# A change to a kernel

A Trainium2 kernel in raw Bass. Each change is traced through the code before it is run; then its result is given, and at the end why.

## The inputs

From the reference program:

~~~python
D_MODEL = 1024
BATCH = 1
SEQ = 256
DEPTH = 1
DEC_BATCH = 1
DEC_SEQ = 1024
PAST_LEN = 128
HEAD_DIM = 64
MIX_WIDTH = D_MODEL
ATTN_WIDTH = MIX_WIDTH // 2
GMLP_WIDTH = MIX_WIDTH - ATTN_WIDTH
N_ATTN_HEADS = ATTN_WIDTH // HEAD_DIM
N_GMLP_GROUPS = GMLP_WIDTH // HEAD_DIM
IN_PROJ_WIDTH = 3 * ATTN_WIDTH + 2 * GMLP_WIDTH
GMLP_CHUNK = 128
DILATED_BRANCHES = ((128, 1), (512, 4), (2048, 16))
ATTN_BLOCK = 64
N_REL_BUCKETS = 32
REL_MAX_DISTANCE = 1024
N_EXPERTS = 16
EC_CAPACITY_FACTOR = 2
D_FF_EXPERT = 2816
DEEPNORM_ALPHA = (2 * DEPTH) ** 0.25
DEEPNORM_BETA = (8 * DEPTH) ** -0.25
LN_EPS = 1e-5
kernel_name = 'hybrid_dilated_attn_gmlp_ec_moe_encoder'
_drawn_inputs = setup_inputs
def setup_inputs(seed: int = 0) -> dict:
    key = jax.random.key(seed)
    ks = jax.random.split(key, 20)
    f32 = jnp.float32
    nrm = lambda k, shape, s: jax.random.normal(k, shape, f32) * s
    return {
        'x_prompt': nrm(ks[0], (BATCH, SEQ, D_MODEL), 1.0),
        'x_sample': nrm(ks[1], (DEC_BATCH, DEC_SEQ, D_MODEL), 1.0),
        'rel_bias_table': nrm(ks[2], (N_REL_BUCKETS, N_ATTN_HEADS), 0.5),
        'w_in': nrm(ks[3], (DEPTH, D_MODEL, IN_PROJ_WIDTH), D_MODEL ** -0.5),
        'b_in': nrm(ks[4], (DEPTH, IN_PROJ_WIDTH), 0.02),
        'gmlp_ln_g': 1.0 + nrm(ks[5], (DEPTH, GMLP_WIDTH), 0.02),
        'gmlp_ln_b': nrm(ks[6], (DEPTH, GMLP_WIDTH), 0.02),
        'gmlp_w_s': nrm(ks[7], (DEPTH, N_GMLP_GROUPS, GMLP_CHUNK, GMLP_CHUNK), GMLP_CHUNK ** -0.5),
        'gmlp_b_s': 1.0 + nrm(ks[8], (DEPTH, N_GMLP_GROUPS, GMLP_CHUNK), 0.02),
        'w_out': nrm(ks[9], (DEPTH, MIX_WIDTH, D_MODEL), MIX_WIDTH ** -0.5 * DEEPNORM_BETA),
        'ln1_g': 1.0 + nrm(ks[10], (DEPTH, D_MODEL), 0.02),
        'ln1_b': nrm(ks[11], (DEPTH, D_MODEL), 0.02),
        'w_router': nrm(ks[12], (DEPTH, D_MODEL, N_EXPERTS), D_MODEL ** -0.5),
        'w_gate': nrm(ks[13], (DEPTH, N_EXPERTS, D_MODEL, D_FF_EXPERT), D_MODEL ** -0.5),
        'w_up': nrm(ks[14], (DEPTH, N_EXPERTS, D_MODEL, D_FF_EXPERT), D_MODEL ** -0.5),
        'w_down': nrm(ks[15], (DEPTH, N_EXPERTS, D_FF_EXPERT, D_MODEL), D_FF_EXPERT ** -0.5 * DEEPNORM_BETA),
        'ln2_g': 1.0 + nrm(ks[16], (DEPTH, D_MODEL), 0.02),
        'ln2_b': nrm(ks[17], (DEPTH, D_MODEL), 0.02),
    }
def setup_inputs(seed=0):
    import zlib
    import numpy as np
    out = dict(_drawn_inputs(seed))
    spreads = {}
    factors = {'b_in': 4.726,
     'gmlp_ln_g': 28.297,
     'gmlp_ln_b': 29.089,
     'gmlp_b_s': 32.613,
     'ln1_b': 2.676,
     'ln2_g': 8.137,
     'ln2_b': 8.21,
     'rel_bias_table': 5.874,
     'ln1_g': 2.688}
    for name, (base, spread) in spreads.items():
        noise = np.random.default_rng([zlib.crc32(name.encode()), seed]).standard_normal(out[name].shape)
        drawn = base * np.exp(spread * noise) if base else spread * noise
        out[name] = __import__('jax').numpy.asarray(drawn.astype(out[name].dtype))
    for name, factor in factors.items():
        out[name] = (out[name] * factor).astype(out[name].dtype)
    return out
~~~

## The kernel

This version passes the check below. Parts that the changes do not touch are left out, as marked.

~~~python
import math
from contextlib import ExitStack
import numpy as np
import concourse.bass as bass
from concourse import mybir
F32 = mybir.dt.float32
F32R = mybir.dt.float32r
U32 = mybir.dt.uint32
ALU = mybir.AluOpType
ACT = mybir.ActivationFunctionType
AX_X = mybir.AxisListType.X
P = 128
D = 1024
KT = D // P
L_PROMPT, L_SAMPLE = 256, 1024
TOKENS = L_PROMPT + L_SAMPLE
TILES = TOKENS // P
PT = L_PROMPT // P
HEADS, HD = 8, 64
AW = HEADS * HD
E_IN = 5 * AW
EXPERTS, FF = 16, 2816
FT = FF // P
CAP_P, CAP_S = 2 * L_PROMPT // EXPERTS, 2 * L_SAMPLE // EXPERTS
SLOTS = CAP_S + CAP_P
ALPHA = 2.0 ** 0.25
EPS = 1e-5
N_BUCKETS, MAX_DIST = 32, 1024
REL = 2 * L_SAMPLE
BIAS_W = L_SAMPLE - P + L_SAMPLE
MASKED = -1e30
CHUNK = 512
CHUNKS = [(c, min(CHUNK, FF - c)) for c in range(0, FF, CHUNK)]
NC = len(CHUNKS)
GU_UNITS = 44
UNITS = GU_UNITS + FT
RING = 20
SPLIT = 6
W_COLS = 256
UW = 1024
QUARTER = 256
FIN_RING = 4
def chunk_of(u):
    c = min(u // 8, NC - 1)
    nk = UW // CHUNKS[c][1]
    pair = (u - 8 * c) // 2
    return c, range(nk * pair, nk * pair + nk), u % 2
BATCH_ENDS = [11, 23, 35, 43, 55, 65]
NB = len(BATCH_ENDS)
FIRST_OF_BATCH = {end - (end - ([-1] + BATCH_ENDS)[i]) + 1: i for i, end in enumerate(BATCH_ENDS)}
CHUNK_END = [8 * c + 7 for c in range(NC - 1)] + [GU_UNITS - 1]
SHORT_BATCH = [min(i for i, b in enumerate(BATCH_ENDS) if b >= end) for end in CHUNK_END]
TURN_AT = [19, 27, 31, 39, 47, 51]
XS_TURN_AT = 55
LAST_SHORT_AT = 60
FIRST_UNITS = 5
FIN_AT = [16, 20, 25, 29, 34, 38, 43, 47, 52, 56]
def relative_rows():
    rel = (L_SAMPLE - 1) - np.arange(REL)
    half = N_BUCKETS // 2
    n = np.abs(rel)
    max_exact = half // 2
    large = max_exact + (np.log(np.maximum(n, 1) / max_exact) / np.log(MAX_DIST / max_exact)
                         * (half - max_exact)).astype(np.int32)
    bucket = np.where(rel > 0, half, 0) + np.where(n < max_exact, n, np.minimum(large, half - 1))
    count = sum(((n <= w // 2) & (n % d == 0)).astype(np.int64) for w, d in ((128, 1), (512, 4), (2048, 16)))
    rows = np.zeros((N_BUCKETS + 1, REL), np.float32)
    rows[bucket, np.arange(REL)] = 1.0
    rows[N_BUCKETS] = np.where(count > 0, np.log(np.maximum(count, 1)), MASKED)
    return rows
def build(nc, a, outs):
# ... lines 72 to 74 left out
    x1_d = nc.dram_tensor("x1_rows", (TOKENS, D), F32, kind="Internal").ap()
    acc_d = nc.dram_tensor("acc_rows", (TOKENS, D), F32, kind="Internal").ap()
    rel_d = nc.dram_tensor("rel_bias", (HEADS, REL), F32, kind="Internal").ap()
    def token_rows(prompt, sample, t):
        return prompt[0, t * P:(t + 1) * P, :] if t < PT else sample[0, (t - PT) * P:(t - PT + 1) * P, :]
    with ExitStack() as ctx:
        def sem(name):
            return ctx.enter_context(nc.semaphore(name))
        psum = ctx.enter_context(nc.psum_tensor("banks", [P, 8, 512], F32))
        HI, LO = 0, 1
        def place(name, start, *shape, dt=F32):
            with ExitStack() as alone:
                if start:
                    alone.enter_context(nc.sbuf_tensor(name + "_below", [P, start], F32))
                return alone.enter_context(nc.sbuf_tensor(name, [P, *shape], dt))[(slice(None),) * (1 + len(shape))]
# ... lines 90 to 109 left out
        def q_tile(et):
            return qT_first[:, et, :] if et < 3 else qT_last[:, 0, :]
# ... lines 112 to 136 left out
        top_val, top_idx, top_idf = top[:, 0, :], top[:, 1, :].bitcast(U32), top[:, 2, :]
# ... lines 138 to 140 left out
        idx = place("idx", 52896, 3, EXPERTS)[:, :, :].bitcast(U32)
# ... lines 142 to 158 left out
        ln2_g, ln2_b = ln2[:, 0, :], ln2[:, 1, :]
        rows_p = place("last_rows_short", 50112, QUARTER)
        fin = [place(f"fin{i}", at, D) for i, at in enumerate((43712, 46784, 51392, 45760))]
# ... lines 162 to 165 left out
        id4 = place("quarter_rows", 17408, P)
# ... lines 167 to 169 left out
        ident = place("ident", 52480, P)
# ... lines 171 to 209 left out
        s_top, s_topT, s_idx_long, s_idx = sem("top_ready"), sem("topT_done"), sem("idx_long_ready"), sem("idx_ready")
# ... lines 211 to 214 left out
        s_hT, s_hh, s_hp, s_hid = sem("hT_done"), sem("hT_high"), sem("hT_short"), sem("hT_low")
        s_gath, s_gath_p = sem("gathered"), sem("gathered_short")
        s_xsT, s_xsTp, s_xsH, s_xsL, s_xsP = sem("xsT_done"), sem("xsT_short_done"), sem("xs_high"), sem("xs_low"), sem("xs_short")
        s_ys, s_scat = sem("ys_ready"), sem("scattered")
        s_acc = [sem(f"acc_in{i}") for i in range(FIN_RING)]
        s_fst, s_frs, s_norm, s_fin = sem("fin_stats_done"), sem("fin_rstd"), sem("normalised"), sem("fin_ready")
        s_ln2, s_out = sem("ln2_in"), [sem(f"out_stored{i}") for i in range(FIN_RING)]
        s_rows15, s_res15, s_lfin = sem("last_rows_in"), sem("last_rows_out"), sem("last_ready")
        AHEAD = 2
        jobs = []
        for t in range(TILES + AHEAD):
            if t < TILES:
                jobs += [("xT", (t, i), "dve") for i in range(2)]
# ... lines 228 to 231 left out
        CH = [(0, 512), (512, 512), (1024, 256)]
        BLOCKS = [("gv", 4 * AW), ("gu", 3 * AW), ("v", 2 * AW), ("k", AW), ("q", 0)]
        WUNITS = [(name, half, c + half * W_COLS) for name, c in BLOCKS for half in range(AW // W_COLS)]
# ... lines 235 to 253 left out
        NU = len(units)
        glen = (L_PROMPT, L_SAMPLE)
        HU = NU // HEADS
        PIECES = [(0, L_PROMPT), (L_PROMPT, L_SAMPLE)]
        HIGH_STEPS = [(what, piece) for piece in range(2) for what in ("k again", "q", "k")]
        LOW_STEPS = [(what, piece) for piece in range(2) for what in ("q", "k")]
        gtile = (0, PT)
        def tile_at(i):
            return (i + PT) % TILES
        def pair(e, c):
            first = (7 * e + c) % 3 * 2
            return first, first + 1
        def short_bank(e, c):
            return 6 + (7 * e + c) % 2
        def xs_banks(e):
            return *pair(e - 1, NC - 2), pair(e - 1, NC - 1)[1], short_bank(e - 1, NC - 1)
        block = ctx.enter_context(nc.Block())
        def unit_src(e, u):
            if u < GU_UNITS:
                c, ks, kind = chunk_of(u)
                c0, n = CHUNKS[c]
                return (w_gate, w_up)[kind][e, ks[0] * P:(ks[-1] + 1) * P, c0:c0 + n].rearrange("(k p) f -> p k f", p=P)
            return w_down[e, (u - GU_UNITS) * P:(u - GU_UNITS + 1) * P, :]
        def unit_dst(n):
            if n % UNITS < GU_UNITS:
                return raw[:, n % RING, :].rearrange("p (k f) -> p k f", k=len(chunk_of(n % UNITS)[1]))
            return raw[:, n % RING, :]
        @block.sync
        def _(sp):
            def load_win(n):
                if n >= 2:
                    sp.wait_ge(s_wl, n - 1)
                c = WUNITS[n][2]
                sp.dma_start(win_raw[:, n % 2], w_in[:, c:c + W_COLS].rearrange("(k p) f -> p k f", p=P)).then_inc(s_win[n % 2], 16)
# ... lines 288 to 313 left out
            def load_relT(h):
                if h >= 2:
                    sp.wait_ge(s_scored, 10 * (h - 1))
                src = bass.AP(tensor=rel_d.tensor, offset=h * REL, ap=[[1, P], [1, BIAS_W]])
                sp.dma_start(relT[:, h % 2, :], src).then_inc(s_relT[h % 2], 16)
# ... lines 319 to 324 left out
            def load_x(t):
                if t >= 2:
                    sp.wait_ge(s_res, t - 1)
                sp.dma_start(x_again[:, t % 2], token_rows(a["x_prompt"], a["x_sample"], tile_at(t))).then_inc(s_xa[t % 2], 16)
# ... lines 329 to 344 left out
                sp.wait_ge(s_x1st[i], 32 * (TILES // 2))
            for u in range(RING):
                if u == 12:
                    sp.wait_ge(s_x1T, TILES)
                if u == 14:
                    sp.wait_ge(s_log, TILES)
                if u == 16:
                    sp.wait_ge(s_idx, 1)
                sp.dma_start(unit_dst(u), unit_src(0, u)).then_inc(s_unit_in[u], 16)
            for i, name in enumerate(("ln2_g", "ln2_b")):
                sp.dma_start(ln2[:, i, :], a[name][0:1, :].to_broadcast([P, D])).then_inc(s_ln2, 16)
            for n in range(RING, EXPERTS * UNITS):
                e, u = divmod(n - RING, UNITS)
# ... lines 358 to 361 left out
        def _(pe):
# ... lines 363 to 365 left out
            def job(name):
                n = jn[0]
                assert jobs[n][0] == name
                if n >= 8:
                    eng, c = jobs[n - 8][2], freed[n - 8]
                    if c > waited[eng]:
                        pe.wait_ge(s_free[eng], c)
                        waited[eng] = c
                jn[0] += 1
                return psum[:, n % 8, :], jobs[n][1]
            def three_parts(out, w_of, x_of, first, last_one):
                for n, (wp, xp) in enumerate(((HI, HI), (HI, LO), (LO, HI))):
                    last = nc.tensor.matmul(out, w_of(wp), x_of(xp), start=first and n == 0, stop=last_one and n == 2)
                return last
            def turn_x(t):
                pe.wait_ge(s_x[t], 16)
                for i in range(2):
                    bank, _ = job("xT")
                    for k in range(4):
                        last = nc.tensor.transpose(bank[:, k * P:(k + 1) * P], x_rows[:, t, (4 * i + k) * P:(4 * i + k + 1) * P], ident)
                    last.then_inc(s_job, 1)
            def rows_unit(name, w, t):
                bank, _ = job(name)
                for k in range(KT):
                    last = three_parts(bank[:, 0:W_COLS], lambda p: x_parts[:, p, k, t * P:(t + 1) * P],
                                       lambda p: w[:, p, k, :], k == 0, k == KT - 1)
                last.then_inc(s_job, 1)
# ... lines 393 to 498 left out
            def x1_transposes(t):
                pe.wait_ge(s_x1, t + 1)
                for k in range(KT):
                    last = nc.tensor.transpose(psum[:, 6 + k // 4, k % 4 * P:(k % 4 + 1) * P], x1[:, t % 2, k * P:(k + 1) * P], ident)
                last.then_inc(s_x1T, 1)
            def logit_parts(t):
                pe.wait_ge(s_x1Tc, t + 1)
                if t >= 1:
                    pe.wait_ge(s_affTc, t)
                for j in range(2):
                    for g in range(4):
                        last = nc.tensor.matmul(psum[32 * g:32 * g + 32, 1, 0:P], wr[:, 2 * g + j, :], x1T[:, t % 2, 2 * g + j, :],
                                                start=j == 0, stop=j == 1)
                last.then_inc(s_lp, 1)
            def logits(t):
                pe.wait_ge(s_lpc, t + 1)
                nc.tensor.matmul(psum[:, 1, 0:EXPERTS], lpart, addup, start=True, stop=True).then_inc(s_log, 1)
            def aff_transpose(t):
                pe.wait_ge(s_aff, t + 1)
                if t >= 1:
                    pe.wait_ge(s_affTc, t)
                nc.tensor.transpose(psum[:, 1, 0:P], aff[:, t % 2, :], ident).then_inc(s_affT, 1)
            for t in range(TILES + 1):
                if t < TILES:
# ... lines 523 to 530 left out
                    x1_transposes(t - 1)
                if t >= 1:
                    logit_parts(t - 1)
            logits(TILES - 1)
            aff_transpose(TILES - 1)
            pe.wait_ge(s_top, 1)
            nc.tensor.transpose(psum[:, 0, 0:80], top_val[0:80, :], ident[0:80, 0:80])
            nc.tensor.transpose(psum[:, 1, 0:80], top_idf[0:80, :], ident[0:80, 0:80])
            nc.tensor.transpose(psum[:, 2, 0:80], id4[0:80, :], ident[0:80, 0:80]).then_inc(s_topT, 1)
            def xs_transposes(e):
                banks = xs_banks(e)
                pe.wait_ge(s_gath, 16 * (e + 1))
                for k in range(KT):
                    last = nc.tensor.transpose(psum[:, banks[k // 4], k % 4 * P:(k % 4 + 1) * P], xs[:, k * P:(k + 1) * P], ident)
                last.then_inc(s_xsT, 1)
                if e % 4 == 0:
                    pe.wait_ge(s_gath_p, 16 * (e // 4 + 1))
                    for k in range(KT):
                        last = nc.tensor.transpose(psum[:, banks[2 + k // 4], k % 4 * P:(k % 4 + 1) * P], xs_p[:, k * P:(k + 1) * P], ident)
                    last.then_inc(s_xsTp, 1)
            pe.wait_ge(s_idx, 1)
            xs_transposes(0)
            def gate_up(e, u):
                c, ks, kind = chunk_of(u)
                n, slot, C = CHUNKS[c][1], (e * UNITS + u) % SPLIT, e * NC + c
                if c == NC - 1 and kind == 0:
                    return
                if ks[0] == 0 and (kind == 0 or c == NC - 1):
                    if c == 2 and e:
                        pe.wait_ge(s_ys, e)
                    elif c != 2 and C >= 3:
                        pe.wait_ge(s_hid, C - 2 if c > 2 else C - 1)
                        pe.wait_ge(s_hp, C - 2 if c > 2 else C - 1)
                both = c == NC - 1
                out = psum[:, pair(e, c)[0], :].rearrange("p (j f) -> p j f", j=2) if both else psum[:, pair(e, c)[kind], 0:n]
                for i, k in enumerate(ks):
                    w_hi, w_lo = (w_parts[:, part, slot - 1:slot + 1, i * n:(i + 1) * n] if both else w_parts[:, part, slot, i * n:(i + 1) * n]
                                  for part in (HI, LO))
                    nc.tensor.matmul(out, xs_parts[:, HI, k, :], w_hi, start=k == 0, stop=False)
                    nc.tensor.matmul(out, xs_parts[:, LO, k, :], w_hi, start=False, stop=False)
                    last = nc.tensor.matmul(out, xs_parts[:, HI, k, :], w_lo, start=False, stop=k == KT - 1)
                last.then_inc(s_unit, 2 if both else 1)
            def short_gate_up(e, end):
                first = BATCH_ENDS[BATCH_ENDS.index(end) - 1] + 1 if end != BATCH_ENDS[0] else 0
                if first == 0:
                    pe.wait_ge(s_xsP, e // 4 + 1)
                for u in range(first, end + 1, 2):
# ... lines 578 to 581 left out
                    elif ks[0] == 0 and c != 1 and e * NC + c >= 2:
                        pe.wait_ge(s_mul_p, e * NC + c - 1 if c else e * NC)
                    for i, k in enumerate(ks):
                        for g in range(4):
# ... lines 586 to 590 left out
            def hidden_transposes(e, c):
                C, n = e * NC + c, CHUNKS[c][1]
                gate_bank, up_bank = pair(e, c)
                pe.wait_ge(s_mul, C + 1)
                pe.wait_ge(s_mul_p, C + 1)
                for i in range(n // P):
                    nc.tensor.transpose(psum[:, gate_bank, i * P:(i + 1) * P], hid[:, c % 2, i * P:(i + 1) * P], ident)
                nc.tensor.transpose(psum[0:n // 4, up_bank, 0:P], hid_p[:, c % 2, 0:n // 4], ident).then_inc(s_hT, 1)
            def down(e, f):
                slot = (e * UNITS + GU_UNITS + f) % SPLIT
# ... lines 601 to 611 left out
            def short_down(e, end):
                first = BATCH_ENDS[BATCH_ENDS.index(end) - 1] + 1 - GU_UNITS
                if first == 0:
                    pe.wait_ge(s_mul_p, e * NC + NC - 1)
                pe.wait_ge(s_hp, e * NC + (end - GU_UNITS) // 4 + 1)
                for f in range(first, end - GU_UNITS + 1):
                    for g in range(4):
                        last = nc.tensor.matmul(psum[32 * g:32 * g + 32, short_bank(e, NC), 0:QUARTER], h_short[:, f, :],
                                                raw[:, (e * UNITS + GU_UNITS + f) % RING, g * QUARTER:(g + 1) * QUARTER],
                                                start=f == 0, stop=f == FT - 1)
                last.then_inc(s_raw, 1)
            for e in range(EXPERTS):
                pe.wait_ge(s_xsL, 2 * (e + 1))
                for u in range(UNITS):
                    pe.wait_ge(s_lo, e * UNITS + u + 1)
                    if u < GU_UNITS:
                        gate_up(e, u)
                    else:
                        down(e, u - GU_UNITS)
                    if u in TURN_AT:
                        hidden_transposes(e, TURN_AT.index(u))
                    if u == XS_TURN_AT and e < EXPERTS - 1:
                        pe.wait_ge(s_hid, e * NC + NC - 1)
                        pe.wait_ge(s_hp, e * NC + (NC if (e + 1) % 4 == 0 else NC - 1))
                        pe.wait_ge(s_mul_p, e * NC + NC)
                        xs_transposes(e + 1)
# ... lines 638 to 644 left out
        def _(act):
            act.dma_start(rowb, a["b_in"][0:1, 4 * AW:5 * AW].to_broadcast([P, AW])).then_inc(s_rowb, 16)
            act.dma_start(table[0:N_BUCKETS, :], a["rel_bias_table"]).then_inc(s_rel_in, 16)
            def split_win(u):
                act.wait_ge(s_win[u % 2], 16 * (u // 2 + 1))
                if u >= 2:
                    act.wait_ge(s_job, unit_jobs[u - 2])
                nc.scalar.copy(win_parts[:, HI, u % 2], win_raw[:, u % 2]).then_inc(s_wh, 1)
# ... lines 653 to 697 left out
            def split_high(step):
                h, (what, piece) = step // len(HIGH_STEPS), HIGH_STEPS[step % len(HIGH_STEPS)]
                c0, cn = PIECES[piece]
                here, cols = slice(HD * (h % 2), HD * (h % 2) + HD), slice(c0, c0 + cn)
                there = slice(HD - HD * (h % 2), 2 * HD - HD * (h % 2))
                if h >= 2 and step % len(HIGH_STEPS) == 0:
                    act.wait_ge(s_qk, HU * (h - 1))
                src = (q_tile(h // 2) if what == "q" else kT[:, h // 2, :])[here, cols]
                dst = (q_parts if what == "q" else k_high)[there if what == "k again" else here, h % 2, cols]
                nc.scalar.copy(dst, src).then_inc(s_sh, 1)
# ... lines 708 to 711 left out
            for n in range(NU + 3):
# ... lines 713 to 723 left out
                if n < NU:
                    L = glen[units[n][1]]
# ... lines 726 to 730 left out
            def cat_copy(t):
                if t >= 2:
                    act.wait_ge(s_mix, t - 1)
                tokens = slice(tile_at(t) * P, (tile_at(t) + 1) * P)
                nc.scalar.copy(catT[:, HI, t % 2, 0:4], attT[:, :, tokens])
                nc.scalar.copy(catT[:, HI, t % 2, 4:8], gmT[:, :, tokens]).then_inc(s_ch, 1)
# ... lines 737 to 760 left out
                    nc.scalar.mul(ax1[:, m % 2], x1[:, m % 2], ALPHA).then_inc(s_ax1, 1)
                    act.wait_ge(s_x1T, m + 1)
                    if m >= 2:
                        act.wait_ge(s_lp, m - 1)
                    nc.scalar.copy(x1T[:, m % 2], psum[:, 6:8, :].rearrange("p b (k c) -> p (b k) c", c=P)).then_inc(s_x1Tc, 1)
            def xs_copy(e):
                act.wait_ge(s_xsT, e + 1)
                banks = xs_banks(e)
                for b in range(2):
                    nc.scalar.copy(xs_parts[:, HI, 4 * b:4 * b + 4, :], psum[:, banks[b], :].rearrange("p (k c) -> p k c", k=4)).then_inc(s_xsH, 1)
                if e % 4 == 0:
                    act.wait_ge(s_xsTp, e // 4 + 1)
                    for b in range(2):
                        last = nc.scalar.copy(xs_short[:, 4 * b:4 * b + 4, :], psum[:, banks[2 + b], :].rearrange("p (k c) -> p k c", k=4))
                    last.then_inc(s_xsP, 1)
            def silu(e, c):
                n = CHUNKS[c][1]
                act.wait_ge(s_unit, e * UNITS + CHUNK_END[c] + 1)
                if e * NC + c >= 2:
                    act.wait_ge(s_mul, e * NC + c - 1)
                nc.scalar.activation(sg[:, c % 2, 0:n], psum[:, pair(e, c)[0], 0:n], ACT.Silu).then_inc(s_silu, 1)
            def silu_short(e, c):
                n4 = CHUNKS[c][1] // 4
                act.wait_ge(s_raw, e * NB + SHORT_BATCH[c] + 1)
                if e * NC + c >= 2:
                    act.wait_ge(s_mul_p, e * NC + c - 1)
                nc.scalar.activation(sg_p[:, c % 2, 0:n4], psum[:, short_bank(e, c), 0:n4], ACT.Silu).then_inc(s_silu_p, 1)
            def hidden_high(e, c):
                f0, nf = CHUNKS[c][0] // P, CHUNKS[c][1] // P
                gate_bank, up_bank = pair(e, c)
                act.wait_ge(s_hT, e * NC + c + 1)
                nc.scalar.copy(h_parts[:, HI, f0:f0 + nf, :], psum[:, gate_bank, 0:nf * P].rearrange("p (f s) -> p f s", s=P)).then_inc(s_hh, 1)
                if nf == 4:
                    nc.scalar.copy(h_short[:, f0:f0 + 4, :],
                                   psum[:, up_bank, 0:P].rearrange("p (f s) -> p f s", s=CAP_P)).then_inc(s_hp, 1)
                else:
                    quarters = psum[0:64, up_bank, 0:P].rearrange("p (f i s) -> p f i s", i=2, s=CAP_P)
                    nc.scalar.copy(h_short[0:64, f0:f0 + 2, :], quarters[:, :, 0, :])
                    nc.scalar.copy(h_short[64:P, f0:f0 + 2, :], quarters[:, :, 1, :]).then_inc(s_hp, 1)
            def ys_rows(e):
                act.wait_ge(s_unit, e * UNITS + UNITS)
                if e:
                    act.wait_ge(s_scat, e * 32)
                for half in range(2):
                    nc.scalar.activation(ys[:, 512 * half:512 * half + 512], psum[:, pair(e, NC)[half], :], ACT.Copy, scale=gates[:, 0, e:e + 1])
            def ys_short(e):
                act.wait_ge(s_raw, e * NB + NB)
                nc.scalar.activation(ys_p, psum[:, short_bank(e, NC), 0:QUARTER], ACT.Copy, scale=gates[:, 1, e:e + 1]).then_inc(s_ys, 1)
            def normalise(i):
                act.wait_ge(s_frs, i + 1)
                nc.scalar.activation(fin[i % FIN_RING], fin[i % FIN_RING], ACT.Identity,
                                     bias=nmr[:, i:i + 1], scale=rstd[:, i:i + 1]).then_inc(s_norm, 1)
            def store(i):
                act.wait_ge(s_fin, i + 1)
                act.dma_start(token_rows(out_prompt, out_sample, i), fin[i % FIN_RING]).then_inc(s_out[i % FIN_RING], 16)
            def unit_high(n):
                act.wait_ge(s_unit_in[n % RING], 16 * (n // RING + 1))
                if n >= SPLIT:
                    act.wait_ge(s_unit, n - SPLIT + 1)
                nc.scalar.copy(w_parts[:, HI, n % SPLIT, :], raw[:, n % RING, :]).then_inc(s_hi, 1)
# ... lines 821 to 847 left out
        def _(dve):
            chain = [0]
            def link(ins):
                chain[0] += 1
                ins.then_inc(s_dch, 1)
                dve.wait_ge(s_dch, chain[0])
            nc.vector.memset(table[N_BUCKETS:N_BUCKETS + 1, :], 1.0).then_inc(s_table1, 1)
            def gmlp_stats(t):
                dve.wait_ge(s_gelu, TILES + t + 1)
                if t:
                    dve.wait_ge(s_stat, t)
                link(nc.vector.bn_stats(stats[:, 0, :], vn[:, t, :]))
                nc.vector.bn_aggr(mv[:, t, :], stats[:, 0, :]).then_inc(s_stat, 1)
            def gmlp_norm(t):
                dve.wait_ge(s_rstd, t + 1)
                link(nc.vector.scalar_tensor_tensor(vn[:, t, :], vn[:, t, :], mv[:, t, 0:1], gln_g, ALU.subtract, ALU.mult))
                nc.vector.scalar_tensor_tensor(vn[:, t, :], vn[:, t, :], rstd[:, t:t + 1], gln_b, ALU.mult, ALU.add).then_inc(s_vn, 1)
            def low(out, whole, high):
                return nc.vector.tensor_tensor(out, whole, high.bitcast(F32), ALU.subtract)
            def split_win(u):
                dve.wait_ge(s_wh, u + 1)
                low(win_parts[:, LO, u % 2], win_raw[:, u % 2], win_parts[:, HI, u % 2]).then_inc(s_wl, 1)
# ... lines 870 to 922 left out
            def split_low(step):
                h, (what, piece) = step // len(LOW_STEPS), LOW_STEPS[step % len(LOW_STEPS)]
                c0, cn = PIECES[piece]
                here, cols = slice(HD * (h % 2), HD * (h % 2) + HD), slice(c0, c0 + cn)
                there = slice(HD - HD * (h % 2), 2 * HD - HD * (h % 2))
                dve.wait_ge(s_sh, len(HIGH_STEPS) * h + HIGH_STEPS.index((what, piece)) + 1)
                if what == "q":
                    low(q_parts[there, h % 2, cols], q_tile(h // 2)[here, cols], q_parts[here, h % 2, cols]).then_inc(s_sl, 1)
                else:
                    low(k_low[here, h % 2, cols], kT[here, h // 2, cols], k_high[here, h % 2, cols]).then_inc(s_sl, 1)
# ... lines 933 to 938 left out
            for n in range(NU + 7):
# ... lines 940 to 942 left out
                if n < NU:
                    h, g, qt = units[n]
                    L = glen[g]
# ... lines 946 to 971 left out
            def cat_low(t):
                dve.wait_ge(s_ch, t + 1)
                tokens = slice(tile_at(t) * P, (tile_at(t) + 1) * P)
                low(catT[:, LO, t % 2, 0:4], attT[:, :, tokens], catT[:, HI, t % 2, 0:4])
                low(catT[:, LO, t % 2, 4:8], gmT[:, :, tokens], catT[:, HI, t % 2, 4:8]).then_inc(s_catTc, 1)
# ... lines 977 to 1000 left out
            def link_res(ins, t):
                ins.then_inc(s_res, 1)
                dve.wait_ge(s_res, t + 1)
            def soft_max(t):
                dve.wait_ge(s_log, t + 1)
                if t:
                    dve.wait_ge(s_smx, t)
                link(nc.vector.reduce_max(lmx, psum[:, 1, 0:EXPERTS], AX_X))
                nc.vector.tensor_scalar(smx[:, t % 2:t % 2 + 1], lmx, -1.0, None, ALU.mult).then_inc(s_smx, 1)
            def soft_norm(t):
                dve.wait_ge(s_sexp, t + 1)
                if t >= 2:
                    dve.wait_ge(s_affT, t - 1)
                dve.wait_ge(s_aff, t) if t else dve.wait_ge(s_att, NU)
                link(nc.vector.reciprocal(rden[:, 0:1], ssum[:, t % 2:t % 2 + 1]))
                nc.vector.tensor_scalar(aff[:, t % 2, 0:EXPERTS], aff_e[:, t % 2], rden[:, 0:1], None, ALU.mult).then_inc(s_aff, 1)
            def aff_copy(t):
                dve.wait_ge(s_affT, t + 1)
                half, col = divmod(t, 4)
                dst = aff_a[32 * half:32 * half + EXPERTS, col * P:(col + 1) * P]
                nc.vector.tensor_copy(dst, psum[0:EXPERTS, 1, 0:P]).then_inc(s_affTc, 1)
            dve.wait_ge(s_ln1, 48)
            link(nc.vector.tensor_tensor(addup, ident[:, 0:EXPERTS], ident[:, 32:32 + EXPERTS], ALU.add))
            link(nc.vector.tensor_tensor(addup, addup, ident[:, 64:64 + EXPERTS], ALU.add))
            nc.vector.tensor_tensor(addup, addup, ident[:, 96:96 + EXPERTS], ALU.add).then_inc(s_addup, 1)
            cat_low(0)
            for k in range(KT):
# ... lines 1028 to 1030 left out
                low(wout_lo[:, k, :], wout[:, k, :], wout_hi[:, k, :]).then_inc(s_ol, 1)
            dve.wait_ge(s_ol, KT)
            link(nc.vector.memset(aff, 0.0))
            link(nc.vector.memset(top[0:80], 0.0))
            link(nc.vector.memset(aff_a[0:80, :], -1.0))
            lists = (aff_a, aff_b)
            def top_round(i, rows):
                cur, nxt = lists[i % 2], lists[(i + 1) % 2]
                v8 = top_val[0:rows, 8 * i:8 * i + 8]
                link(nc.vector.max(v8, cur[0:rows, :]))
                nc.vector.max_index(top_idx[0:rows, 8 * i:8 * i + 8], v8, cur[0:rows, :])
                link(nc.vector.match_replace(nxt[0:rows, :], v8, cur[0:rows, :], -1.0))
            LONG = TILES - PT
# ... lines 1044 to 1060 left out
            aff_copy(TILES - 1)
            for i in range(9, 12):
                top_round(i, 48)
            dve.wait_ge(s_affTc, TILES)
            for i in range(12, CAP_S // 8):
                top_round(i, 80)
            link(nc.vector.memset(id4[0:80, :], 0.0))
            link(nc.vector.tensor_copy(top_idf[0:80, :], top_idx[0:80, :]))
            mine = slice(CAP_S - CAP_P, CAP_S)
            for g in range(4):
                if g < 3:
                    nc.vector.tensor_copy(top_val[64:80, 32 * g:32 * g + 32], top_val[64:80, mine])
                nc.vector.tensor_scalar(id4[64:80, 32 * g:32 * g + 32], top_idf[64:80, mine], 4.0, float(g), ALU.mult, ALU.add)
            nc.vector.tensor_copy(top_idf[64:80, 0:CAP_P], top_idf[64:80, mine])
            v1, i1, v2, i2 = top_val[0:EXPERTS, :], top_idf[0:EXPERTS, :], second[0:EXPERTS, 0, :], second[0:EXPERTS, 1, :]
            won = first_wins[0:EXPERTS, :]
            nc.vector.tensor_scalar(i2, top_idf[32:48, ::-1], float(L_PROMPT + L_SAMPLE // 2), None, ALU.add)
            nc.vector.tensor_scalar(i1, i1, float(L_PROMPT), None, ALU.add)
            link(nc.vector.tensor_copy(v2, top_val[32:48, ::-1]))
            nc.vector.tensor_tensor(won, v1, v2, ALU.is_ge)
            link(nc.vector.tensor_tensor(i1, i1, i2, ALU.subtract))
            nc.vector.tensor_tensor(v1, v1, v2, ALU.max)
            link(nc.vector.tensor_tensor(i1, i1, won, ALU.mult))
            nc.vector.tensor_tensor(i1, i1, i2, ALU.add).then_inc(s_top, 1)
            dve.wait_ge(s_topT, 1)
            nc.vector.tensor_copy(idx[:, 0, :], psum[:, 1, 0:EXPERTS]).then_inc(s_idx_long, 1)
            nc.vector.tensor_copy(idx[:, 1, :], psum[:, 1, 64:64 + EXPERTS])
            for g in range(2):
                nc.vector.tensor_copy(gates[:, g, :], psum[:, 0, 64 * g:64 * g + EXPERTS])
            nc.vector.tensor_copy(idx[:, 2, :], psum[:, 2, 64:80])
            for g in range(4):
                nc.vector.tensor_scalar(idx_four[32 * g:32 * g + 32, :], psum[32 * g:32 * g + 32, 2, 64 + g:80:4], -float(g), 0.25,
                                        ALU.add, ALU.mult)
            nc.vector.tensor_scalar(out_idx[:, 0:1], psum[:, 1, EXPERTS - 1:EXPERTS], -float(L_PROMPT), None, ALU.add).then_inc(s_idx, 1)
            def xs_low(e):
                for b in range(2):
                    ks = slice(4 * b, 4 * b + 4)
                    dve.wait_ge(s_xsH, 2 * e + b + 1)
                    low(xs_parts[:, LO, ks, :], psum[:, xs_banks(e)[b], :].rearrange("p (k c) -> p k c", k=4), xs_parts[:, HI, ks, :]).then_inc(s_xsL, 1)
            def hidden(e, c):
                n = CHUNKS[c][1]
                dve.wait_ge(s_silu, e * NC + c + 1)
                dve.wait_ge(s_unit, e * UNITS + CHUNK_END[c] + 1)
                if e * NC + c >= 2:
                    dve.wait_ge(s_hT, e * NC + c - 1)
                up = psum[:, pair(e, c)[0], n:2 * n] if c == NC - 1 else psum[:, pair(e, c)[1], 0:n]
                nc.vector.tensor_tensor(hid[:, c % 2, 0:n], sg[:, c % 2, 0:n], up, ALU.mult).then_inc(s_mul, 1)
            def hidden_short(e, c):
                n4 = CHUNKS[c][1] // 4
                dve.wait_ge(s_silu_p, e * NC + c + 1)
                if e * NC + c >= 2:
                    dve.wait_ge(s_hT, e * NC + c - 1)
                nc.vector.tensor_tensor(hid_p[:, c % 2, 0:n4], sg_p[:, c % 2, 0:n4], psum[:, short_bank(e, c), n4:2 * n4], ALU.mult).then_inc(s_mul_p, 1)
            def hidden_low(e, c):
                f0, nf = CHUNKS[c][0] // P, CHUNKS[c][1] // P
                dve.wait_ge(s_hh, e * NC + c + 1)
                low(h_parts[:, LO, f0:f0 + nf, :], psum[:, pair(e, c)[0], 0:nf * P].rearrange("p (f s) -> p f s", s=P),
                    h_parts[:, HI, f0:f0 + nf, :]).then_inc(s_hid, 1)
            def final_stats(i):
                t = fin[i % FIN_RING]
                dve.wait_ge(s_acc[i % FIN_RING], 16 * (i // FIN_RING + 1))
                if i:
                    dve.wait_ge(s_fst, i)
                for j in range(2):
                    ins = nc.vector.bn_stats(fin_stats[:, j, :], t[:, j * 512:(j + 1) * 512])
                link(ins)
                nc.vector.bn_aggr(mv[:, i, :], fin_stats).then_inc(s_fst, 1)
            def final_affine(i):
                if i == 0:
                    dve.wait_ge(s_ln2, 32)
                dve.wait_ge(s_norm, i + 1)
                t = fin[i % FIN_RING]
                link(nc.vector.tensor_tensor(t, t, ln2_g, ALU.mult))
                nc.vector.tensor_tensor(t, t, ln2_b, ALU.add).then_inc(s_fin, 1)
            for e in range(EXPERTS):
                for u in range(UNITS):
# ... lines 1137 to 1146 left out
                    if u - 7 in TURN_AT:
                        hidden_low(e, TURN_AT.index(u - 7))
                    if u == XS_TURN_AT + 8 and e < EXPERTS - 1:
                        xs_low(e + 1)
                    if e == EXPERTS - 1 and u in FIN_AT:
                        final_stats(FIN_AT.index(u))
                    if e == EXPERTS - 1 and u - 8 in FIN_AT:
                        final_affine(FIN_AT.index(u - 8))
            def last_stats(rows, count, mv_t):
                for j in range(2):
                    ins = nc.vector.bn_stats(fin_stats[0:count, j, :], rows[0:count, j * 512:(j + 1) * 512])
                link(ins)
                link(nc.vector.bn_aggr(mv_t, fin_stats[0:count]))
                dve.sem_inc(s_fst, 1)
            def last_norm(rows, count, g, ready):
                r = rows[0:count, :]
                link(nc.vector.scalar_tensor_tensor(r, r, mv[0:count, g, 0:1], ln2_g[0:count], ALU.subtract, ALU.mult))
                dve.wait_ge(s_frs, ready)
                nc.vector.scalar_tensor_tensor(r, r, rstd[0:count, g:g + 1], ln2_b[0:count], ALU.mult, ALU.add).then_inc(s_lfin, 1)
            dve.wait_ge(s_rows15, 32)
            dve.wait_ge(s_fst, TILES)
            dve.wait_ge(s_norm, TILES)
            dve.wait_ge(s_raw, EXPERTS * NB)
            dve.wait_ge(s_out[3], 16 * ((TILES - 3 + FIN_RING - 1) // FIN_RING))
            for g in range(4):
                on = slice(32 * g, 32 * g + 32)
# ... lines 1173 to 1186 left out
        def _(pool):
            chain = [0]
            def link(ins):
                chain[0] += 1
                ins.then_inc(s_pool, 1)
                pool.wait_ge(s_pool, chain[0])
            nc.gpsimd.memset(ident, 0.0).then_inc(s_ident, 1)
            link(nc.gpsimd.memset(half_neg, -0.5))
            pool.wait_ge(s_ident, 1)
            nc.gpsimd.affine_select(out=ident, in_=ident, compare_op=ALU.not_equal, fill=1.0, base=0,
                                    pattern=[[-1, P]], channel_multiplier=1).then_inc(s_ident, 1)
            def rstds(lo, hi):
                for n in range(lo, hi):
                    t = n % TILES
                    pool.wait_ge(s_stat, n + 1)
                    if n:
                        pool.wait_ge(s_rstd, n)
                    link(nc.gpsimd.tensor_scalar(veps, mv[:, t, 1:2], EPS, None, ALU.add))
                    nc.gpsimd.tensor_tensor(rstd[:, t:t + 1], veps, half_neg, ALU.pow).then_inc(s_rstd, 1)
            rstds(0, 2 * TILES)
            acc_q = acc_d.rearrange("t (q c) -> (t q) c", q=4)
            def rows_at(g, e, count):
                return bass.IndirectOffsetOnAxis(ap=idx[0:count, g, e:e + 1], axis=0)
            def gather(e):
                pool.indirect_dma_start(xs, None, x1_d, rows_at(0, e, P)).then_inc(s_gath, 16)
                if e % 4 == 0:
                    if e == 0:
                        pool.wait_ge(s_idx, 1)
                    pool.indirect_dma_start(xs_p, None, x1_d,
                                            bass.IndirectOffsetOnAxis(ap=idx_four[:, e // 4:e // 4 + 1], axis=0)).then_inc(s_gath_p, 16)
            for i in range(2):
                pool.wait_ge(s_x1st[i], 32 * (TILES // 2))
            pool.wait_ge(s_idx_long, 1)
            gather(0)
            pool.wait_ge(s_xsT, 1)
            gather(1)
            for e in range(EXPERTS - 1):
                pool.wait_ge(s_ys, e + 1)
                pool.indirect_dma_start(acc_d, rows_at(0, e, P), ys, None, compute_op=ALU.add).then_inc(s_scat, 16)
                pool.indirect_dma_start(acc_q, rows_at(2, e, P), ys_p, None, compute_op=ALU.add).then_inc(s_scat, 16)
                pool.wait_ge(s_scat, e * 32 + 32)
                pool.wait_ge(s_xsT, e + 2)
                if e < EXPERTS - 2:
                    gather(e + 2)
            pool.indirect_dma_start(xs, None, acc_d, rows_at(0, EXPERTS - 1, P)).then_inc(s_rows15, 16)
            pool.indirect_dma_start(rows_p, None, acc_q, rows_at(2, EXPERTS - 1, P)).then_inc(s_rows15, 16)
            def fetch(i):
                pool.dma_start(fin[i % FIN_RING], acc_d[i * P:(i + 1) * P, :]).then_inc(s_acc[i % FIN_RING], 16)
            def final_rstd(n, t, rows):
                pool.wait_ge(s_fst, n + 1)
                if n:
                    pool.wait_ge(s_frs, n)
                link(nc.gpsimd.tensor_scalar(veps[0:rows], mv[0:rows, t, 1:2], EPS, None, ALU.add))
                return nc.gpsimd.tensor_tensor(rstd[0:rows, t:t + 1], veps[0:rows], half_neg[0:rows], ALU.pow)
            for i in range(FIN_RING):
                fetch(i)
            for i in range(TILES):
                link(final_rstd(i, i, P))
                nc.gpsimd.tensor_scalar(nmr[:, i:i + 1], mv[:, i, 0:1], rstd[:, i:i + 1], -1.0, ALU.mult, ALU.mult).then_inc(s_frs, 1)
                if 2 <= i < TILES - FIN_RING + 2:
                    pool.wait_ge(s_out[(i - 2) % FIN_RING], 16 * ((i - 2) // FIN_RING + 1))
                    fetch(i - 2 + FIN_RING)
            final_rstd(TILES, 1, CAP_P).then_inc(s_frs, 1)
            for i in range(FIN_RING):
                pool.wait_ge(s_out[i], 16 * ((TILES - i + FIN_RING - 1) // FIN_RING))
            pool.wait_ge(s_lfin, 1)
            pool.indirect_dma_start(out_prompt[0], rows_at(1, EXPERTS - 1, CAP_P), xs_p[0:CAP_P, :], None).then_inc(s_res15, 16)
            final_rstd(TILES + 1, 0, CAP_S).then_inc(s_frs, 1)
            pool.wait_ge(s_lfin, 2)
            pool.indirect_dma_start(out_sample[0], bass.IndirectOffsetOnAxis(ap=out_idx[:, 0:1], axis=0), xs, None).then_inc(s_res15, 16)
            pool.wait_ge(s_res15, 32)
NAMES = ["x_prompt", "x_sample", "rel_bias_table", "w_in", "b_in", "gmlp_ln_g", "gmlp_ln_b", "gmlp_w_s", "gmlp_b_s",
         "w_out", "ln1_g", "ln1_b", "w_router", "w_gate", "w_up", "w_down", "ln2_g", "ln2_b"]
def kernel(**inputs):
# ... lines 1261 to 1265 left out
    for name in NAMES + list(constants):
        x = constants[name] if name in constants else np.ascontiguousarray(inputs[name])
        arrays["in_" + name] = x
        aps[name] = nc.dram_tensor("in_" + name, x.shape, mybir.dt.from_np(x.dtype), kind="ExternalInput").ap()
    outs = [nc.dram_tensor(n, (1, length, D), F32, kind="ExternalOutput").ap()
# ... lines 1271 to 1275 left out
~~~

## The check

Each version is built for the chip and then run in the instruction-level simulator with its race detector on. The run must end, and the outputs must be finite and agree with the reference within bounds. A version can fail by a data race, a semaphore race, a deadlock, NaN or inf, wrong values, a read of memory that it has not written, or a refusal by the build. The simulator fills memory that was never written with NaN and refuses most reads of bytes that still belong to an earlier tile.

## Change 1, to the kernel above

~~~diff
--- before.py
+++ after.py
@@ -54,6 +54,7 @@
 XS_TURN_AT = 55
 LAST_SHORT_AT = 60
 FIRST_UNITS = 5
+BEFORE_GATHER = 10
 FIN_AT = [16, 20, 25, 29, 34, 38, 43, 47, 52, 56]
 def relative_rows():
     rel = (L_SAMPLE - 1) - np.arange(REL)
@@ -218,6 +219,7 @@
         s_ys, s_scat = sem("ys_ready"), sem("scattered")
         s_acc = [sem(f"acc_in{i}") for i in range(FIN_RING)]
         s_fst, s_frs, s_norm, s_fin = sem("fin_stats_done"), sem("fin_rstd"), sem("normalised"), sem("fin_ready")
+        s_fin_last = sem("fin_last_ready")
         s_ln2, s_out = sem("ln2_in"), [sem(f"out_stored{i}") for i in range(FIN_RING)]
         s_rows15, s_res15, s_lfin = sem("last_rows_in"), sem("last_rows_out"), sem("last_ready")
         AHEAD = 2
@@ -266,6 +268,8 @@
         def short_bank(e, c):
             return 6 + (7 * e + c) % 2
         def xs_banks(e):
+            if e == 0:
+                return 4, 5, 3, 6
             return *pair(e - 1, NC - 2), pair(e - 1, NC - 1)[1], short_bank(e - 1, NC - 1)
         block = ctx.enter_context(nc.Block())
         def unit_src(e, u):
@@ -348,6 +352,8 @@
                     sp.wait_ge(s_x1T, TILES)
                 if u == 14:
                     sp.wait_ge(s_log, TILES)
+                if u == BEFORE_GATHER:
+                    sp.wait_ge(s_gath, 16)
                 if u == 16:
                     sp.wait_ge(s_idx, 1)
                 sp.dma_start(unit_dst(u), unit_src(0, u)).then_inc(s_unit_in[u], 16)
@@ -534,15 +540,18 @@
             logits(TILES - 1)
             aff_transpose(TILES - 1)
             pe.wait_ge(s_top, 1)
+            nc.tensor.transpose(psum[:, 1, 0:80], top_idf[0:80, :], ident[0:80, 0:80]).then_inc(s_topT, 1)
+            pe.wait_ge(s_top, 2)
             nc.tensor.transpose(psum[:, 0, 0:80], top_val[0:80, :], ident[0:80, 0:80])
-            nc.tensor.transpose(psum[:, 1, 0:80], top_idf[0:80, :], ident[0:80, 0:80])
+            nc.tensor.transpose(psum[:, 3, 0:80], top_idf[0:80, :], ident[0:80, 0:80])
             nc.tensor.transpose(psum[:, 2, 0:80], id4[0:80, :], ident[0:80, 0:80]).then_inc(s_topT, 1)
             def xs_transposes(e):
                 banks = xs_banks(e)
                 pe.wait_ge(s_gath, 16 * (e + 1))
                 for k in range(KT):
                     last = nc.tensor.transpose(psum[:, banks[k // 4], k % 4 * P:(k % 4 + 1) * P], xs[:, k * P:(k + 1) * P], ident)
-                last.then_inc(s_xsT, 1)
+                    if k % 4 == 3:
+                        last.then_inc(s_xsT, 1)
                 if e % 4 == 0:
                     pe.wait_ge(s_gath_p, 16 * (e // 4 + 1))
                     for k in range(KT):
@@ -621,8 +630,10 @@
                                                 start=f == 0, stop=f == FT - 1)
                 last.then_inc(s_raw, 1)
             for e in range(EXPERTS):
-                pe.wait_ge(s_xsL, 2 * (e + 1))
+                pe.wait_ge(s_xsL, 2 * e + 1)
                 for u in range(UNITS):
+                    if u < 8 and chunk_of(u)[1][0] == KT // 2 and u % 2 == 0:
+                        pe.wait_ge(s_xsL, 2 * e + 2)
                     pe.wait_ge(s_lo, e * UNITS + u + 1)
                     if u < GU_UNITS:
                         gate_up(e, u)
@@ -764,9 +775,9 @@
                         act.wait_ge(s_lp, m - 1)
                     nc.scalar.copy(x1T[:, m % 2], psum[:, 6:8, :].rearrange("p b (k c) -> p (b k) c", c=P)).then_inc(s_x1Tc, 1)
             def xs_copy(e):
-                act.wait_ge(s_xsT, e + 1)
                 banks = xs_banks(e)
                 for b in range(2):
+                    act.wait_ge(s_xsT, 2 * e + b + 1)
                     nc.scalar.copy(xs_parts[:, HI, 4 * b:4 * b + 4, :], psum[:, banks[b], :].rearrange("p (k c) -> p k c", k=4)).then_inc(s_xsH, 1)
                 if e % 4 == 0:
                     act.wait_ge(s_xsTp, e // 4 + 1)
@@ -811,7 +822,10 @@
                 nc.scalar.activation(fin[i % FIN_RING], fin[i % FIN_RING], ACT.Identity,
                                      bias=nmr[:, i:i + 1], scale=rstd[:, i:i + 1]).then_inc(s_norm, 1)
             def store(i):
-                act.wait_ge(s_fin, i + 1)
+                if i < TILES - 1:
+                    act.wait_ge(s_fin, i + 1)
+                else:
+                    act.wait_ge(s_fin_last, 1)
                 act.dma_start(token_rows(out_prompt, out_sample, i), fin[i % FIN_RING]).then_inc(s_out[i % FIN_RING], 16)
             def unit_high(n):
                 act.wait_ge(s_unit_in[n % RING], 16 * (n // RING + 1))
@@ -1064,14 +1078,7 @@
             dve.wait_ge(s_affTc, TILES)
             for i in range(12, CAP_S // 8):
                 top_round(i, 80)
-            link(nc.vector.memset(id4[0:80, :], 0.0))
             link(nc.vector.tensor_copy(top_idf[0:80, :], top_idx[0:80, :]))
-            mine = slice(CAP_S - CAP_P, CAP_S)
-            for g in range(4):
-                if g < 3:
-                    nc.vector.tensor_copy(top_val[64:80, 32 * g:32 * g + 32], top_val[64:80, mine])
-                nc.vector.tensor_scalar(id4[64:80, 32 * g:32 * g + 32], top_idf[64:80, mine], 4.0, float(g), ALU.mult, ALU.add)
-            nc.vector.tensor_copy(top_idf[64:80, 0:CAP_P], top_idf[64:80, mine])
             v1, i1, v2, i2 = top_val[0:EXPERTS, :], top_idf[0:EXPERTS, :], second[0:EXPERTS, 0, :], second[0:EXPERTS, 1, :]
             won = first_wins[0:EXPERTS, :]
             nc.vector.tensor_scalar(i2, top_idf[32:48, ::-1], float(L_PROMPT + L_SAMPLE // 2), None, ALU.add)
@@ -1082,9 +1089,17 @@
             nc.vector.tensor_tensor(v1, v1, v2, ALU.max)
             link(nc.vector.tensor_tensor(i1, i1, won, ALU.mult))
             nc.vector.tensor_tensor(i1, i1, i2, ALU.add).then_inc(s_top, 1)
+            mine = slice(CAP_S - CAP_P, CAP_S)
+            link(nc.vector.memset(id4[0:80, :], 0.0))
+            for g in range(4):
+                if g < 3:
+                    nc.vector.tensor_copy(top_val[64:80, 32 * g:32 * g + 32], top_val[64:80, mine])
+                nc.vector.tensor_scalar(id4[64:80, 32 * g:32 * g + 32], top_idf[64:80, mine], 4.0, float(g), ALU.mult, ALU.add)
             dve.wait_ge(s_topT, 1)
             nc.vector.tensor_copy(idx[:, 0, :], psum[:, 1, 0:EXPERTS]).then_inc(s_idx_long, 1)
-            nc.vector.tensor_copy(idx[:, 1, :], psum[:, 1, 64:64 + EXPERTS])
+            nc.vector.tensor_copy(top_idf[64:80, 0:CAP_P], top_idf[64:80, mine]).then_inc(s_top, 1)
+            dve.wait_ge(s_topT, 2)
+            nc.vector.tensor_copy(idx[:, 1, :], psum[:, 3, 64:64 + EXPERTS])
             for g in range(2):
                 nc.vector.tensor_copy(gates[:, g, :], psum[:, 0, 64 * g:64 * g + EXPERTS])
             nc.vector.tensor_copy(idx[:, 2, :], psum[:, 2, 64:80])
@@ -1150,7 +1165,7 @@
                         xs_low(e + 1)
                     if e == EXPERTS - 1 and u in FIN_AT:
                         final_stats(FIN_AT.index(u))
-                    if e == EXPERTS - 1 and u - 8 in FIN_AT:
+                    if e == EXPERTS - 1 and u - 8 in FIN_AT[:-1]:
                         final_affine(FIN_AT.index(u - 8))
             def last_stats(rows, count, mv_t):
                 for j in range(2):
@@ -1218,14 +1233,14 @@
                 pool.wait_ge(s_x1st[i], 32 * (TILES // 2))
             pool.wait_ge(s_idx_long, 1)
             gather(0)
-            pool.wait_ge(s_xsT, 1)
+            pool.wait_ge(s_xsT, 2)
             gather(1)
             for e in range(EXPERTS - 1):
                 pool.wait_ge(s_ys, e + 1)
                 pool.indirect_dma_start(acc_d, rows_at(0, e, P), ys, None, compute_op=ALU.add).then_inc(s_scat, 16)
                 pool.indirect_dma_start(acc_q, rows_at(2, e, P), ys_p, None, compute_op=ALU.add).then_inc(s_scat, 16)
                 pool.wait_ge(s_scat, e * 32 + 32)
-                pool.wait_ge(s_xsT, e + 2)
+                pool.wait_ge(s_xsT, 2 * (e + 2))
                 if e < EXPERTS - 2:
                     gather(e + 2)
             pool.indirect_dma_start(xs, None, acc_d, rows_at(0, EXPERTS - 1, P)).then_inc(s_rows15, 16)
@@ -1246,6 +1261,10 @@
                 if 2 <= i < TILES - FIN_RING + 2:
                     pool.wait_ge(s_out[(i - 2) % FIN_RING], 16 * ((i - 2) // FIN_RING + 1))
                     fetch(i - 2 + FIN_RING)
+            t = fin[(TILES - 1) % FIN_RING]
+            pool.wait_ge(s_norm, TILES)
+            link(nc.gpsimd.tensor_tensor(t, t, ln2_g, ALU.mult))
+            nc.gpsimd.tensor_tensor(t, t, ln2_b, ALU.add).then_inc(s_fin_last, 1)
             final_rstd(TILES, 1, CAP_P).then_inc(s_frs, 1)
             for i in range(FIN_RING):
                 pool.wait_ge(s_out[i], 16 * ((TILES - i + FIN_RING - 1) // FIN_RING))
~~~

### Trace

1. Hunks in order.
- `BEFORE_GATHER = 10`: a new wait on `s_gath` at 16 before unit 10's load on the sync queue.
- `s_fin_last`: a new semaphore.
- `xs_banks(0)`: now 4, 5, 3, 6.
- PE: `top_idf` is transposed twice (bank 1, then bank 3), with `s_top` and `s_topT` each reaching 2.
- `xs_transposes`: two `s_xsT` increments per expert.
- PE expert loop: the `s_xsL` wait is split in two.
- `xs_copy`: a wait per half.
- `store`: the last tile waits on `s_fin_last`.
- DVE: `id4`, `top_val` and short `top_idf` work moves behind the first `s_top`; `idx[:, 1]` reads bank 3.
- `final_affine(9)` leaves DVE.
- Pool: `s_xsT` thresholds are doubled, and Pool does the last tile's affine.

2. Can the new sync wait deadlock? `gather(0)` needs `s_x1st`, which sync itself awaits earlier, and `s_idx_long`. The latter needs `s_topT` 1, which needs `s_top` 1, which needs the top-k rounds. None of these needs units 10 and up: the expert work that consumes them starts after the gather. `gather(1)` is issued only after `s_xsT` 2, which PE reaches after its own wait for `s_gath` 16. So no increment of `gather(1)` can stand in for the first DMA's 16. The later waits at units 12, 14 and 16 remain, so units 10 to 19 only arrive later.

3. Old `xs_banks(0)`: pair(-1, 4) gives (-3)%3 = 0, banks 0, 1; pair(-1, 5)[1] = 3; the short bank is 6. Only the first two change. Who used 4 and 5 before? The mix banks are in lines left out, but `x1_transposes(9)` waits `s_x1` 10, and x1 is computed from the mix result, so those reads precede. Banks 6 and 7 are the ones `x1_transposes` uses.

Who writes 4 and 5 next? pair(0, 2) = 4, 5, first written at unit 16, with no wait of its own, since C = 2 skips both branches. By then PE has passed the unit-4 wait for `s_xsL` 2, so DVE's `low`, and before it ACT's copy, have read both banks. Closed by `pe.wait_ge(s_xsL, 2 * e + 2)`.

4. Top-index handshake. PE: `pe.wait_ge(s_top, 1)`, `top_idf` into bank 1, `s_topT` 1. Meanwhile DVE clears `id4` (linked), then writes `top_val[64:80]` and `id4[64:80]`. The first transpose reads neither. DVE's overwrite of `top_idf[64:80, 0:CAP_P]` follows `dve.wait_ge(s_topT, 1)`, so it cannot overtake the read.

That copy carries the second `s_top`. Do the earlier id4 and top_val writes complete before it? They are earlier on DVE's strict FIFO, and the increment fires on completion of the later instruction. PE then reads all three sources and writes banks 0, 3 and 2.

5. Values after the move: `id4` reads columns 96:128 of `top_idf`, untouched until then. The copies into `top_val[64:80, 0:96]` read columns 96:128. Expert rows 0:16 were merged before `s_top` 1, on other partitions. Bank 1 columns 0:16 therefore hold the merged long indices, and `out_idx` still reads bank 1, which PE does not touch before `s_idx`. Bank 3 columns 64:80 hold the short indices after their move to columns 0:32. These are the same numbers as before.

6. Bank 3 then serves xs_short for e = 0. `pe.wait_ge(s_idx, 1)` stands unchanged before `xs_transposes(0)`, and `s_idx` follows the `idx[:, 1]` read. Unit 9 (c = 1, kind 1) writes bank 3 next. Its high part needs `s_unit` 4, hence `s_xsL` 1, hence `xs_copy(0)` begun on ACT; ACT is in order, so `unit_high(9)` ends after the short copy, and the `s_lo` wait carries that to PE.

7. `s_xsT` counts. At e = 0, k = 3 gives 1 and k = 7 gives 2. ACT waits 2e+b+1: 1, 2; for e = 7, 15 and 16; for e = 15, 31 and 32. Pool waits 2 before `gather(1)`, then 2(e+2): 4 at e = 0, 32 at e = 14. `xs` is never overwritten before its second half is turned. Counts agree.

8. Early start for e = 0. Units 0 to 3 use k 0 to 3 (nk = 2). Unit 4 has ks[0] = 4 = KT//2 and kind 0, so the second wait comes exactly there, and unit 5 follows it. Units 0 and 1 write banks 0 and 1, which are no longer xs banks.

9. Early start for e ≥ 1. `xs_banks(e)` begins with pair(e-1, 4): 7e-3 ≡ 7e mod 3, so it equals pair(e, 0). For e = 1 both are banks 2, 3. Unit 0 writes bank 2, guarded by `s_xsL` 3. Unit 1 writes bank 3, which xs half 1 still occupies, while `s_xsL` 4 is awaited only at unit 4. Is anything else between? Unit 1 waits `s_lo` 66e+2. On DVE, `xs_low(e + 1)` with both halves sits in iteration 63 of the preceding expert. If the low of a unit sits in its own iteration, units 0 and 1 of the next expert follow it, and the FIFO closes the gap.

The call for the low part is among the lines left out of that loop. The printed offsets fit this placement: `hidden_low` comes 7 iterations after the turn, and SPLIT lets split parts run 6 ahead of PE. Moving only expert 0's banks also fits, since only there would some unit lows precede `xs_low(0)`. The reliance is real, but no printed line breaks it.

10. Pool's last affine. fin[9%4] = fin[1]. `pool.wait_ge(s_norm, TILES)` follows `normalise(9)`, fed by `s_frs` 10 from Pool itself just before, so there is no cycle. The first product is linked, the second increments `s_fin_last`, and operands are fp32 in SBUF, legal on GpSimd; each core works on its own partitions.

Who orders the ln2 load before Pool? DVE waits `s_ln2` 32 in `final_affine(0)`, raising `s_fin` 1; ACT's `store(0)` waits for it and raises `s_out[0]`; Pool waits `s_out[0]` 16 at i = 2. Closed transitively.

11. Stores 0 to 8 wait `s_fin` 1 to 9, and nine affines remain in `FIN_AT[:-1]`. Store 9 waits `s_fin_last` 1, incremented before Pool reaches its `s_out` waits; `s_out[1]` reaches 48 from tiles 1, 5 and 9. DVE's tail waits `s_norm` and `s_out[3]`. It had no wait for store 9 of fin[1] before either, and its remaining lines are left out; rows_p at 50112 does not overlap fin[1] at 46784 to 47808.

12. Weighing: the handshakes, counts and ends close. The riskiest new access is unit 1 of experts 1 to 15 writing the second xs bank, closed by the `s_lo` wait together with DVE's program order if the low parts sit as the offsets suggest. Otherwise it would be a data race on PSUM. The forecast is a pass.

Verdict before the run: it passes the check (chance of passing: 77 in 100).

### Result

The version passed the check. It also gave the right result on a Trainium2 chip.

## Why change 1 passed

A near version failed with a data race:

~~~text
PsumBankConflict: PSUM bank conflict (core 0): PE WRITE(banks) and the earlier Activation READ(banks) both use PSUM bank 1, partitions 0-31, and nothing orders them: the earlier instruction is Activation instruction #374 and engine PE is only synchronized with Activation instructions through #373.
Prior Instruction I-20064 : ACT TensorCopy wait:S[xsT_done]>=2 out=[dt.float32r@xs_parts_set+512:[[2048, 128], [1, 512]]] in=[dt.float32@banks_set+512:[[4096, 128], [1, 512]]]  update:S[xs_high]++1
[cut]
~~~

From that version to this one:

~~~diff
--- before.py
+++ after.py
@@ -269,4 +269,6 @@
             return 6 + (7 * e + c) % 2
         def xs_banks(e):
+            if e == 0:
+                return 4, 5, 3, 6
             return *pair(e - 1, NC - 2), pair(e - 1, NC - 1)[1], short_bank(e - 1, NC - 1)
         block = ctx.enter_context(nc.Block())
~~~

PE may now start expert e after `pe.wait_ge(s_xsL, 2 * e + 1)`, with only the first half of `xs` split. No `s_xsL` wait at unit 1 covers the second half; `s_xsL` 2e+2 comes at unit 4. For expert 0 the formula gives banks 0, 1, 3, 6 (`pair(-1, 4)` is 0, 1), and unit 1 writes `pair(0, 0)[1]`, bank 1, which held that second half. The line `return 4, 5, 3, 6` moves the two halves to banks 4 and 5, next written from unit 16, after the unit-4 wait.

The near version lacks that line. Its message names Activation's read of bank 1 after `S[xsT_done]>=2`, the second-half copy, and says PE is ordered only through #373, one Activation instruction earlier, likely the first-half copy. The PE write is not named; likely unit 1's first matmul.

The rule is in the message and the Trainium skill's PSUM page: two engines must not use one bank and quadrant unordered. For later experts `pair(e-1, 4)` still equals `pair(e, 0)`. There `s_lo`, with `xs_low` issued on DVE in iteration 63 of the preceding expert, likely orders them; the call for the unit lows is left out.

The trace in hindsight. The forecast was right. Steps 3 and 8 decide it: expert 0's banks move from 0, 1 to 4, 5, while "Units 0 and 1 write banks 0 and 1". Recounted: `s_xsT` ends at 32, `mine` is 96:128, `s_out[1]` reaches 48, and unit 9's high part waits for `s_unit` 4. Step 9 rested on left-out lines, as it says; the pass settles that experts 1 to 15 are ordered in the simulator, and the near version's conflict is at the copy that waits for `xsT_done` 2, which is expert 0's; this agrees with its guess that expert 0 alone lacked that order. The chip result was right too. Step 3's mix banks and step 11's DVE tail also rested partly on left-out lines; the run raised nothing there.

To carry over. When one wait is split so that a consumer starts on the first half, list every PSUM bank it writes before the second wait and check that none still holds the second half. Do the first trip separately, since the order that protects later trips may not exist yet.
